# A change to a kernel

A Trainium2 kernel in Tile. Each change is traced through the code before it is run; then its result is given, and at the end why.

## The inputs

From the reference program:

~~~python
D_MODEL = 1024
BATCH = 1
SEQ = 1024
DEPTH = 2
GRID_W = 64
CTX_LEN = 256
INNER = 2 * D_MODEL
NA_HEADS = 16
NA_DIM = D_MODEL // NA_HEADS
NA_WIDTH = NA_HEADS * NA_DIM
NA_WIN_H = 8
NA_WIN_W = 16
ML_HEADS = 4
ML_DIM = D_MODEL // ML_HEADS
ML_WIDTH = ML_HEADS * ML_DIM
ML_CHUNK = 64
HG_HEADS = 16
HG_KDIM = 128
HG_VDIM = INNER // HG_HEADS
HG_KW = HG_HEADS * HG_KDIM
HG_VW = HG_HEADS * HG_VDIM
HG_CHUNK = 32
ROPE_BASE = 10000.0
EPS = 1e-6
N_AB = (DEPTH + 1) // 2
N_C = DEPTH // 2
AB_SIZES = (NA_WIDTH,) * 4 + (ML_WIDTH,) * 5 + (4 * ML_HEADS,)
C_SIZES = (HG_KW, HG_KW, HG_KW, HG_VW, HG_VW)
AB_IN = sum(AB_SIZES)
C_IN = sum(C_SIZES)
F32 = jnp.float32
kernel_name = "hybrid_na_mlstm_hgrn2_dit"
_drawn_inputs = setup_inputs
def setup_inputs(seed: int = 0) -> dict:
    key = jax.random.key(seed)
    ks = jax.random.split(key, 22)
    def nrm(k, shape, s):
        return jax.random.normal(k, shape, F32) * s
    f_bias = jnp.linspace(3.0, 6.0, ML_HEADS, dtype=F32)
    b_gate_ab = jnp.concatenate([nrm(ks[8], (N_AB, ML_HEADS), 0.1),
                                 f_bias + nrm(ks[9], (N_AB, ML_HEADS), 0.1),
                                 nrm(ks[10], (N_AB, ML_HEADS), 0.1),
                                 f_bias + nrm(ks[11], (N_AB, ML_HEADS), 0.1)], axis=-1)
    return {
        "x": nrm(ks[0], (BATCH, SEQ, D_MODEL), 1.0),
        "c": nrm(ks[1], (BATCH, D_MODEL), 1.0),
        "ctx": nrm(ks[2], (BATCH, CTX_LEN, D_MODEL), 1.0),
        "c_ctx": nrm(ks[3], (D_MODEL,), 1.0),
        "norm_w": 1.0 + nrm(ks[4], (DEPTH, D_MODEL), 0.05),
        "w_ada": nrm(ks[5], (DEPTH, D_MODEL, 3 * D_MODEL), 0.5 * D_MODEL ** -0.5),
        "b_ada": nrm(ks[6], (DEPTH, 3 * D_MODEL), 0.02),
        "w_in_ab": nrm(ks[7], (N_AB, D_MODEL, AB_IN), D_MODEL ** -0.5),
        "b_gate_ab": b_gate_ab,
        "q_norm_a": 1.0 + nrm(ks[12], (N_AB, NA_DIM), 0.05),
        "k_norm_a": 1.0 + nrm(ks[13], (N_AB, NA_DIM), 0.05),
        "rpb_a": nrm(ks[14], (N_AB, NA_HEADS, 2 * NA_WIN_H - 1, 2 * NA_WIN_W - 1), 0.1),
        "h_norm_b": 1.0 + nrm(ks[15], (N_AB, ML_WIDTH), 0.05),
        "w_out_ab": nrm(ks[16], (N_AB, INNER, D_MODEL), INNER ** -0.5),
        "w_in_c": nrm(ks[17], (N_C, D_MODEL, C_IN), D_MODEL ** -0.5),
        "lb_c": nrm(ks[18], (DEPTH, HG_KW), 0.5),
        "h_norm_c": 1.0 + nrm(ks[19], (N_C, HG_VW), 0.05),
        "w_out_c": nrm(ks[20], (N_C, INNER, D_MODEL), INNER ** -0.5),
    }
def setup_inputs(seed=0):
    import zlib
    import numpy as np
    out = dict(_drawn_inputs(seed))
    spreads = {}
    factors = {'q_norm_a': 8.0,
     'k_norm_a': 8.0,
     'rpb_a': 64.0,
     'h_norm_b': 8.0,
     'lb_c': 6.071,
     'h_norm_c': 5.867}
    for name, (base, spread) in spreads.items():
        noise = np.random.default_rng([zlib.crc32(name.encode()), seed]).standard_normal(out[name].shape)
        drawn = base * np.exp(spread * noise) if base else spread * noise
        out[name] = jnp.asarray(drawn.astype(out[name].dtype))
    for name, factor in factors.items():
        out[name] = (out[name] * factor).astype(out[name].dtype)
    return out
~~~

## The kernel

This version passes the check below. Parts that the changes do not touch are left out, as marked.

~~~python
from contextlib import ExitStack, contextmanager
from itertools import islice
import numpy as np
import concourse.bass as bass
import concourse.tile as tile
from concourse import mybir
from concourse.masks import make_identity
F32 = mybir.dt.float32
F32R = mybir.dt.float32r
U8 = mybir.dt.uint8
AF = mybir.ActivationFunctionType
ALU = mybir.AluOpType
# ... lines 13 to 15 left out
P = 128
D = 1024
KD = D // P
LAT = 1024
CTX = 256
SQ = 256
T = LAT + CTX
NT = T // P
# ... lines 24 to 37 left out
class Prog:
# ... lines 39 to 44 left out
    def t(self, pool, shape, dt=F32, tag=None, bufs=None):
        kw = {} if bufs is None else {"bufs": bufs}
        return pool.tile(list(shape), dt, tag=tag, name=self.nm(tag), **kw)
    def scratch(self, pool, name, shape):
        return self.a["dbg_" + name] if "dbg_" + name in self.a else self.t(pool, shape, F32, name)
    def ps(self, tag, shape, bufs=None):
        n = int(np.prod(shape[1:]))
        t = self.t(self.pp, [P, 512], F32, tag, bufs)
        v = t[: shape[0], :n]
        if len(shape) == 3:
            v = v.rearrange("p (a b) -> p a b", a=shape[1])
        return v
    def split(self, hi, lo, x):
        nc = self.nc
        m = nc.scalar.copy(hi, x)
        nc.vector.tensor_tensor(out=lo, in0=x, in1=hi.bitcast(F32), op=ALU.subtract)
        return m
    def wblock(self, pool, tag, srcs, nk, n, rawp=None, rawb=3, rawt="wraw", later=None, ring=None):
# ... lines 63 to 103 left out
    def dense(self, ps, lh, ll, rh, rl, nk, start=True, stop=True, skip=False):
# ... lines 105 to 111 left out
        hh, hl = self.hh, self.hl
# ... lines 113 to 118 left out
        hh, hl = self.hh, self.hl
# ... lines 120 to 134 left out
        ps = self.ps("ad", [P, 512])
# ... lines 136 to 151 left out
        def done(ps):
            rows = self.t(pool, [P, 512], F32, "adarow", 1)
            nc.scalar.copy(rows, ps)
            p4 = self.ps("tr", [P, 4, 8])
            pick = self.ident.rearrange("p (j r) -> p j r", r=32)[:, :, 0:2]
            for m in range(4):
                nc.tensor.matmul(p4[:, m, :], lhsT=rows[:, m * P : (m + 1) * P], rhs=pick, start=True, stop=True)
            pss = self.t(pool, [P, 16, 2], F32, "adass", 1)
            nc.vector.tensor_copy(
                pss.rearrange("p (j m) v -> p m j v", m=4), p4.rearrange("p m (j v) -> p m j v", v=2)
            )
            bias = self.badap[:, l, :].rearrange("p (s k) -> p s k", s=2)
            for v in range(2):
                add = lambda i, s: nc.vector.tensor_tensor(
                    out=ab[:, i, v, :], in0=pss[:, 8 * s : 8 * s + 8, v], in1=bias[:, s, :], op=ALU.add
                )
                add(1, 0)
                add(0, 1)
                nc.vector.scalar_tensor_tensor(
                    out=ab[:, 0, v, :], in0=ab[:, 0, v, :], scalar=1.0, in1=self.normw[:, l, :],
                    op0=ALU.add, op1=ALU.mult,
                )
# ... lines 174 to 219 left out
        at = [(l, b, 32 * (2 * l + b)) for l in range(2) for b in range(2)]
# ... lines 221 to 223 left out
        def done(ps):
            nc.vector.tensor_tensor(out=bg, in0=ps, in1=bg, op=ALU.add)
            for l, b, r in at:
                nc.sync.dma_start(out=self.gated[l, :, b * 512 : (b + 1) * 512], in_=bg[r : r + 2, :])
# ... lines 228 to 232 left out
        nc.scalar.activation(n if jk is None else jk, xt, AF.Square, accum_out=ss)
        self.rsqrt(r, ss, 1.0 / D)
        nc.vector.tensor_scalar(out=n, in0=xt, scalar1=r, scalar2=None, op0=ALU.mult)
    def mod_tr(self, l, xn, tt, pool, sink, js=range(KD)):
        nc = self.nc
        v = 1 if tt >= LAT // P else 0
        m = len(xn)
        g = 4 // m
        for j in js[::g]:
            p = self.ps("tr", [P, g, m * P])
            for jj in range(g):
                for i in range(m):
                    nc.tensor.transpose(
                        p[:, jj, i * P : (i + 1) * P], xn[i][:, (j + jj) * P : (j + jj + 1) * P], self.ident
                    )
            for jj in range(g):
                A = self.ab[l][:, 0, v, j + jj : j + jj + 1]
                B = self.ab[l][:, 1, v, j + jj : j + jj + 1]
                tmp = self.t(pool, [P, max(m, self.ntw) * P], F32, "ntmp", 4)[:, 0 : m * P]
                if (j + jj) % 2 == 0:
                    nc.scalar.activation(tmp, p[:, jj, :], AF.Identity, scale=A, bias=B)
                else:
                    nc.vector.tensor_scalar(out=tmp, in0=p[:, jj, :], scalar1=A, scalar2=B, op0=ALU.mult, op1=ALU.add)
                sink(j + jj, tmp)
    def open_h(self, es):
        self.hpool = es.enter_context(self.tc.tile_pool(name=self.nm("hp"), bufs=1, side="right"))
        self.hh = self.t(self.hpool, [P, KD, T], F32R, "hh", 1)
        self.hl = self.t(self.hpool, [P, KD, T], F32R, "hl", 1)
    def h_sink(self, t0, n=2 * P):
        nc = self.nc
        def sink(j, tmp):
            hh, hl = self.hh[:, j, t0 : t0 + n], self.hl[:, j, t0 : t0 + n]
            m = nc.scalar.copy(hh, tmp)
            self.h_last = m, nc.vector.tensor_tensor(out=hl, in0=tmp, in1=hh.bitcast(F32), op=ALU.subtract)
        return sink
    def gate_cols(self, pool, dma):
        a = self.a["wab"]
        raw, hi, lo = [self.t(pool, [P, KD, 272], dt, "wv" + c, 1) for c, dt in (("r", F32), ("h", F32R), ("l", F32R))]
        for c, n, c0 in ((0, 256, 2 * D), (256, 16, 9 * D)):
# ... lines 272 to 279 left out
        c0 = b * 256
# ... lines 281 to 284 left out
    def proj_wide(self, c0, dst, pool, order, gate=None, steps=iter(())):
# ... lines 286 to 288 left out
        for tt in order:
# ... lines 290 to 302 left out
    def proj_out_tr(self, c0, dst, steps=iter(())):
# ... lines 304 to 314 left out
    def proj_out(self, c0, dst, gate=None, order=range(0, NT, 2), mark=False, w=None):
        nc = self.nc
        w = w or self.wring([self.a["wab"][:, c0 : c0 + 256]], 256)
        for n, tt in enumerate(order):
# ... lines 319 to 330 left out
        self.nc.scalar.activation(out, ps, AF.Tanh, scale=0.5)
# ... lines 332 to 341 left out
    def urgent(self):
        p = self.tc.cur_priority
        self.tc.cur_priority = p - 1000000
        yield
        self.tc.cur_priority = p
    def ml_ahead(self, part, h, pool=None, mark=False, steps=iter(())):
        i = "qkvoz".index(part)
        c0 = (4 + i) * D + h * 256
        gate = {"o": self.gate_o, "z": self.gate_z}.get(part)
        if part in "qk":
            self.proj_out_tr(c0, self.mt[4 * i + h], steps)
        elif pool:
            order = [8, 9] + (list(range(8)) if part == "v" else [4, 3, 5, 2, 6, 1, 7, 0])
# ... lines 355 to 358 left out
    def ml_gates(self, pool, keep):
        nc, a = self.nc, self.a
        pad = self.t(pool, [P, NT, P], F32, "gpad", 1)
# ... lines 362 to 450 left out
    def ml_load(self, h, pool):
        nc = self.nc
        st = {"k": {}, "q": {}, "v": {}, "S": {}}
        def load(t0, order):
            q = self.rope("q", h, t0, pool, "mqT", 6)
            kT = self.rope("k", h, t0, pool, "mkT", 2)
            for i in order:
                tt, s = t0 + i, slice(i * P, (i + 1) * P)
                v = self.t(pool, [P, 258], F32, "mv", MLB)
                nc.gpsimd.memset(v[:, 256:257], 1.0)
                nc.gpsimd.memset(v[:, 257:258], 0.0)
                nc.sync.dma_start(out=v[:, 0:256], in_=self.md[h, tt * P : (tt + 1) * P, :])
                st["v"][tt] = v
                st["q"][tt] = q[:, :, s]
                p = self.ps("tr", [P, 2, P])
                for j in range(2):
                    m = nc.tensor.transpose(p[:, j, :], kT[:, j, s], self.ident)
                    if h == 0 and t0 == 8:
                        self.behind(m, self.mark)
                st["k"][tt] = self.t(pool, [P, 256], F32, "mkn", MLB)
                nc.scalar.copy(st["k"][tt].rearrange("p (j f) -> p j f", j=2), p)
                ps = self.ps("s", [P, P])
                for j in range(2):
                    nc.tensor.matmul(ps, lhsT=kT[:, j, s], rhs=q[:, j, s], start=(j == 0), stop=(j == 1))
                st["S"][tt] = self.t(pool, [P, P], F32, "mST", MLB)
                nc.scalar.copy(st["S"][tt], ps)
# ... lines 477 to 496 left out
    def ml_rec(self, h, st, pool, nxt):
# ... lines 498 to 502 left out
        ready = []
# ... lines 504 to 516 left out
        for i in range(NT):
# ... lines 518 to 580 left out
            ready = ready[n:]
# ... lines 582 to 606 left out
    def na_qk(self, p2, pool):
# ... lines 608 to 612 left out
        for tt in range(0, NT, 2):
# ... lines 614 to 616 left out
            raw = self.t(self.wp, [P, 2, 256], F32, "ev", 2)
# ... lines 618 to 651 left out
        c0 = 3 * D + p2 * P
# ... lines 653 to 773 left out
    def out_y(self, tt, q, ysrc, yp, bufs, raws=None, tag="y", ks=((0, 4), (4, 4)), late=None):
        pl, tg, nb = raws or (yp, "wraw", self.yraws)
        hi, lo = [], []
        for k, n in ks:
            yh = self.t(yp, [P, 512], F32R, tag + "h", bufs)
            yl = self.t(yp, [P, 512], F32R, tag + "l", bufs)
            k0 = q * 8 + k
            if callable(ysrc):
                yr = ysrc(k0, tt)
            else:
                yr = self.t(pl, [P, 512], F32, tg, nb)
                self.nc.sync.dma_start(
                    out=yr[:, 0 : n * P].rearrange("p (j t) -> p j t", j=n),
                    in_=ysrc[k0 : k0 + n, :, tt * P : (tt + 1) * P].rearrange("j p t -> p j t"),
                )
            m = self.split(yh[:, 0 : n * P], yl[:, 0 : n * P], yr[:, 0 : n * P])
            if late:
                self.behind(m, late)
            for j in range(n):
                hi.append(yh[:, j * P : (j + 1) * P])
                lo.append(yl[:, j * P : (j + 1) * P])
        return hi, lo
    def out_sum(self, ps, w, tt, qs, ysrc, yp, bufs, ys=None):
        mm = self.nc.tensor.matmul
        for q in qs:
            yh, yl = ys[q] if ys else self.out_y(tt, q, ysrc, yp, 2 * bufs)
# ... lines 800 to 804 left out
    def out_ahead(self, wsrc, nt, ysrc, yp, rings, raws, ys=None):
        acc = self.t(yp, [P, nt, 512], F32, "oacc", 1)
        rows = lambda q: [wsrc[q * D : (q + 1) * D, 512:D]]
        w = self.wblock(None, "wo", rows(0), 8, 512, raws[0], ring=rings[0])
        for tt in range(nt):
            ps = self.ps("mm", [P, 512])
            self.out_sum(ps, w, tt, (0,), ysrc, yp, 2, ys)
            ys = None
            self.nc.scalar.copy(acc[:, tt, :], ps)
        return acc, self.wblock(None, "wo", rows(1), 8, 512, raws[1], ring=rings[1])
    def out_part(self, w, t0, q, ysrc, yp, sink, raws=None, ts=range(4), late=None):
        for t in ts:
            ps = self.ps("mm", [P, 512])
            self.out_sum(ps, w, t0 + t, (q,), ysrc, yp, 2, {q: self.out_y(t0 + t, q, ysrc, yp, 4, raws, late=late)})
            sink(t, ps)
    def out_tile(self, w, b, tt, ysrc, xsrc, xt, yp, op, bufs, ys=None, part=None):
        nc = self.nc
        ps = self.ps("mm", [P, 512])
        self.out_sum(ps, w, tt, (0, 1) if part is None else (1,), ysrc, yp, bufs, ys)
        s = slice(b * 512, (b + 1) * 512)
        nc.sync.dma_start(out=xt, in_=xsrc[:, s])
        g = self.t(op, [P, 512], F32, "og", 1)
        v = 1 if tt >= LAT // P else 0
        if part is not None:
            nc.vector.tensor_tensor(out=part, in0=ps, in1=part, op=ALU.add)
            ps = part
# ... lines 831 to 838 left out
    def seg(self):
        with self.tc.issue_after(self.last_pe.ins) if self.last_pe else ExitStack():
            yield
    def hg_f(self, h, pool, w=None):
        nc, a = self.nc, self.a
        c0 = 2 * 2048 + h * P
        lb, olb = self.lb[:, 0, h : h + 1], self.lb[:, 1, h : h + 1]
        fp = pool if h % 2 else self.fp
        F = self.t(fp, [P, 2, LAT], F32, "gF", 1)
        Fc = self.t(fp, [P, 2, CTX], F32, "gFc", 1)
        w = w or self.wring([a["wc"][:, c0 : c0 + P]], P)
        def part(t0, n):
            ps = self.ps("mm", [P, n])
            with self.seg():
                m = self.proj_tr(ps, w, 0, t0, n)
            self.last_pe = m
            dst = Fc[:, 1, :] if t0 == LAT else F[:, 1, t0 : t0 + 512]
            nc.scalar.activation(dst, ps, AF.Sigmoid)
            nc.vector.tensor_scalar(out=dst, in0=dst, scalar1=olb, scalar2=lb, op0=ALU.mult, op1=ALU.add)
        parts = [lambda x=x: part(*x) for x in ((LAT, CTX), (512, 512), (0, 512))]
        return F, Fc, parts
    def hg_proj(self, h, pool, FF=None):
        dma = self.nc.sync.dma_start
        F, Fc, parts = FF or self.hg_f(h, pool)
        dma(out=F[:, 0, :], in_=self.fd[h, :, 0:LAT])
        dma(out=Fc[:, 0, :], in_=self.fd[h, :, LAT:T])
        q = {}
        for hf in (1, 0):
# ... lines 867 to 918 stand in the diff
            t, c = n
            return [lambda k, x=x: x[:, 4 * c + k, 512 * t : 512 * t + 512] for x in (hh, hl)]
        def prod(ps, w, n, first):
# ... lines 922 to 976 stand in the diff
                else:
                    nc.vector.tensor_scalar(
                        out=o, in0=o, scalar1=self.lb[:, 1, h : h + 1], scalar2=self.lb[:, 0, h : h + 1],
                        op0=ALU.mult, op1=ALU.add,
# ... lines 981 to 990 stand in the diff
                if c not in ctx:
                    ctx[c] = self.ps("tr", [P, CTX])
                with self.seg():
                    self.last_pe = self.dense(
                        ctx[c], w.h, w.l, lambda k: hh[:, k0 + k, LAT:T], lambda k: hl[:, k0 + k, LAT:T], 4, not stop, stop
# ... lines 996 to 1012 stand in the diff
                if u:
                    cpart(0, w, 0, False)
            def P2():
                w = form("P2")
                prod(t["a"], w, (0, 1), False)
                finish(0, 0, t["a"])
                if u:
                    cpart(0, w, 4, True)
            def C0():
                cpart(0, forms[(0, "P1")], 0, False)
                cpart(0, forms[(0, "P2")], 4, True)
            def P4():
                t["d"] = self.ps("x", [P, 512])
                prod(t["d"], form("P4"), (1, 1), True)
            def P6():
                t["b"] = self.ps("x", [P, 512])
# ... lines 1029 to 1062 stand in the diff
        col = lambda i: a["wc"][:, i * 2048 + h * P : i * 2048 + (h + 1) * P]
        w = w or self.wblock(pool, "wz", [col(3), col(4)], KD, 256)
        v = self.t(pool, [P, NT, P], F32, "gv", 2)
        ps = self.ps("mm", [P, CTX])
        with self.seg():
            self.last_pe = self.proj_tr(ps, w, 0, LAT, CTX)
        vT = self.t(pool, [P, CTX], F32, "gEc", 1)
        nc.scalar.copy(vT, ps)
        pt = self.ps("tr", [P, 2, P])
        for j in range(2):
            nc.tensor.transpose(pt[:, j, :], vT[:, j * P : (j + 1) * P], self.ident)
        nc.scalar.copy(v[:, 8:10, :], pt)
        st["v"], st["wz"] = v, w
    def hg_vz(self, st, pool):
        nc, v, w = self.nc, st["v"], st["wz"]
        st["ss"] = [self.t(pool, [P, 4], F32, "gss", 2) for _ in range(2)]
        z = st["z"] = self.t(pool, [P, NT - 2, P], F32, "gz", 1)
        for tt in (6, 4, 2, 0):
            ps = self.ps("mm", [P, 2, 256])
            for j in range(2):
                with self.seg():
                    self.last_pe = self.proj_nat(ps[:, j, :], w, tt + j, 0, 256)
# ... lines 1085 to 1091 left out
    def hg_ctx(self, st, pool):
        nc = self.nc
        Fc, v = st["Fc"], st["v"]
        E = self.t(pool, [P, 2, CTX], F32, "gEc", 1)
        k = self.t(pool, [P, 2, CTX], F32, "gq", 2)
        nc.vector.memset(E[:, 0, CTX - 1 : CTX], 1.0)
        nc.vector.memset(E[:, 1, 0:1], 1.0)
        zz = self.zero[:, 0 : CTX - 1]
        nc.vector.tensor_tensor_scan(E[:, 0, 0 : CTX - 1][:, ::-1], Fc[:, 0, 1:CTX][:, ::-1], zz, 1.0, ALU.mult, ALU.add)
        nc.vector.tensor_tensor_scan(E[:, 1, 1:CTX], Fc[:, 1, 0 : CTX - 1], zz, 1.0, ALU.mult, ALU.add)
# ... lines 1102 to 1104 left out
        with self.seg():
# ... lines 1106 to 1108 left out
        self.last_pe = m
        kn = self.t(pool, [P, 4, P], F32, "gknc", 1)
        nc.scalar.copy(kn, p)
        yield
        S = []
        u = self.ps("s", [P, 2, P])
        with self.seg():
# ... lines 1116 to 1120 left out
        self.last_pe = m
        for d in range(2):
            s = self.t(pool, [P, P], F32, f"gS{d}", 8)
            nc.vector.tensor_copy(s, u[:, d, :])
            S.append(s)
        yield S
    def hg_intra(self, h, st, pool, prev):
        nc = self.nc
        F, q = st["F"], st["q"]
        K = self.t(pool, [P, 2, LAT], F32, "gK", 1)
        nc.vector.tensor_scalar(out=K, in0=F, scalar1=-1.0, scalar2=1.0, op0=ALU.mult, op1=ALU.add)
        if h == 0:
            self.Q = self.t(pool, [P, 2, LAT], F32, "gQ", 1)
        Q = self.Q
        ks = [self.t(pool, [P, 512], F32, "gkn", 4) for _ in range(2)]
        halves = [(hf, slice(hf * 512, (hf + 1) * 512)) for hf in (1, 0)]
# ... lines 1137 to 1154 left out
        self.last_pe = m
        tiles = self.hg_vz(st, pool)
        for lev in range(7):
# ... lines 1158 to 1162 left out
            if lev == 3:
                ctx = self.hg_ctx(st, pool)
                next(ctx)
            if lev == 4:
                S = next(ctx)
# ... lines 1168 to 1187 left out
        self.last_pe = m
    def hg_level(self, H, lev, pool):
# ... lines 1190 to 1192 left out
        K, Q, A, D, Tt = H["K"], H["Q"], H.get("A"), H["D"], H["T"]
        pick = lambda t: _skew(t[:, 0, :].rearrange("p (b s i) -> p b s i", s=2, i=h), 2, n)
        out = self.ps("s", [P, 8, 64])
        def update(t, o, step):
            v = bass.AP(t.tensor, t.offset, [list(t.ap[0]), [n + h, 2], [2 * h, nb], [1, h]])
            tot = bass.AP(Tt.tensor, Tt.offset + o, [list(Tt.ap[0]), [step, 2], [2, nb], [0, h]])
            nc.vector.tensor_tensor(out=v, in0=v, in1=tot, op=ALU.mult)
# ... lines 1200 to 1240 left out
        self.last_pe = m
# ... lines 1242 to 1258 left out
                nc.tensor.matmul(o, lhsT=H["A"][:, c, :], rhs=v[:, c, :], start=True, stop=False)
# ... lines 1260 to 1271 left out
        self.last_pe = m
    def quarters(self, pool, tags):
        two = [self.t(pool, [P, 2 * SQ], F32, t, n) for t, n in tags]
        return [t[:, i * SQ : (i + 1) * SQ] for t in two for i in range(2)]
    def wo_sums(self, i, j, pool, *tags):
# ... lines 1277 to 1282 left out
        sub = lambda o, x, y: nc.gpsimd.tensor_tensor(out=q[o], in0=q[x], in1=q[y], op=ALU.subtract)
# ... lines 1284 to 1318 left out
    def build(self):
        tc, nc, a = self.tc, self.nc, self.a
        dma = nc.sync.dma_start
        with ExitStack() as es:
# ... lines 1323 to 1332 left out
            x1 = lambda tt: a["out"][tt * P : (tt + 1) * P] if tt < 8 else self.x1[(tt - 8) * P : (tt - 7) * P]
# ... lines 1334 to 1344 left out
            def load(name, shape, eng=nc.gpsimd):
                t = self.t(cp, shape, F32, name)
                eng.dma_start(out=t, in_=a[name])
                return t
# ... lines 1349 to 1389 left out
            self.wp = l0.enter_context(tc.tile_pool(name="w0", bufs=2))
# ... lines 1391 to 1395 left out
            with self.pp.phase(ad=2, e=2), tc.tile_pool(name="pre", bufs=2) as pool:
# ... lines 1397 to 1407 left out
                def load_x(tt):
                    if tt < 4:
                        xts[tt] = self.t(pool, [P, D], F32, "x0", 4)
                    elif tt % 2 == 0:
                        two = self.t(pool, [P, 2 * D], F32, "adar", 3)
# ... lines 1413 to 1420 left out
                def value(tt, tag, ks=range(KD)):
# ... lines 1422 to 1434 left out
                    last = nc.vector.tensor_copy(self.graw[:, tt, :], ps[:, 256:272])
# ... lines 1436 to 1444 left out
                wv = self.gate_cols(pool, dma_next)
# ... lines 1446 to 1455 left out
                for t0 in range(4, NT, 2):
# ... lines 1457 to 1459 left out
                    for tt in range(t0, t0 + 2):
                        last = value(tt, "e" if t0 == 6 else "mm")
            with self.pp.phase(ad=1), tc.tile_pool(name="gates", bufs=1) as pool:
# ... lines 1463 to 1466 left out
                def first():
# ... lines 1468 to 1471 left out
                steps = iter([first] + chunks[1:])
                with tc.issue_after(x_dma.ins), tc.issue_after(hm.ins), tc.issue_after(lm.ins):
                    self.na_values(1, gp, steps)
                with self.filler():
                    self.ml_ahead("q", 0, steps=steps)
            gates.close()
            with tc.tile_pool(name="na", bufs=2) as pool, self.pp.phase(tq=1, s=2, acc=1):
                qk = self.na_qk(0, pool)
                z = self.na_z(0, pool)
                ahead = [("k", 0), ("q", 1), ("k", 1), ("q", 2), ("k", 2), ("q", 3)]
                for p2 in range(8):
                    self.na_attn(p2, qk, z, pool)
                    if p2 < 7:
# ... lines 1485 to 1487 left out
                        else:
                            self.ml_ahead(*ahead[p2 - 1])
# ... lines 1490 to 1495 left out
            with tc.tile_pool(name="ml", bufs=2) as pool, self.pp.phase(s=2, acc=2):
# ... lines 1497 to 1512 left out
                ys = [self.out_y(0, 0, self.yd, pool, 2, (self.wp, "wraw", 3), "wx")]
# ... lines 1514 to 1516 left out
                yp = wr.enter_context(tc.tile_pool(name="oy", bufs=1, side="right"))
                wo = (yp, "wo", 8)
                acc, w2 = self.out_ahead(
                    a["woab"], NT, self.yd, yp, ([(self.wp, "w", 6)] * 6 + [wo] * 2, [wo] * 8),
                    [[self.wp, 3, "wraw"]] * 2, ys,
# ... lines 1522 to 1524 left out
            lk = self.fp = l1.enter_context(tc.tile_pool(name="hgk", bufs=1))
            self.ntw = 1
            with tc.tile_pool(name="op0", bufs=2) as op, ExitStack() as wl:
                self.gate_bc(0, op, 2, 1)
                later = []
                wl1 = wl.enter_context(tc.tile_pool(name="wo1", bufs=1))
                raws = [yp, 3, "woraw"]
                rings = [(wl1, "wo", 14)] * 14 + [None] * 2
                w1 = self.wo_half(a["woab"], rings, raws, later)
                rest = later[14:]
                del later[14:]
                for tt in [8, 9, 3, 4, 2, 5, 1, 6, 0, 7]:
                    xt = self.t(op, [P, D], F32, "ox", 2)[:, 512:D]
                    self.out_tile(w2, 1, tt, self.yd, self.xin(tt), xt, yp, op, 2, part=acc[:, tt, :])
                    nc.gpsimd.dma_start(out=x1(tt)[:, 512:D], in_=xt)
                    for ld in later[:2]:
                        ld()
                    later = later[2:]
                self.zero = self.t(lk, [P, CTX], F32, "gzero", 1)
                nc.vector.memset(self.zero, 0.0)
                self.lmask = self.t(lk, [P, 7, 64], U8, "glm8", 1)
                lm = self.t(op, [P, D], F32, "nx", 1)[:, 0 : 7 * P].rearrange("p (l f) -> p l f", f=P)
                dma(out=lm, in_=a["glm"])
                for b in range(2):
                    s = slice(b * 64, (b + 1) * 64)
# ... lines 1550 to 1556 stand in the diff
                rh = right.enter_context(ExitStack())
                self.open_h(rh)
                rings[14:] = [(self.wp, "w", 4)] * 2
                self.rawp = op
                raws[:] = [op, 3, "wraw"]
# ... lines 1562 to 1570 stand in the diff
                    dma(out=xt[:, 512:D], in_=x1(tt)[:, 512:D])
                    if tt < 8:
# ... lines 1573 to 1595 stand in the diff
                for h in range(16):
                    hv, (Sf, Sb) = self.hg_intra(h, st, pool, prev)
                    nxt, parts = self.hg_proj(h + 1, pool) if h < 15 else (None, [lambda: None] * 3)
                    self.hg_close(hv, 1, pool)
                    parts[0]()
                    self.hg_close(hv, 0, pool)
                    Sf, Sb = {0: Sf}, {7: Sb}
                    ub = self.hg_states(st, hv, 1, 4, 8)
                    self.hg_chain(hv, 1, Sb, ub, range(7, 3, -1), pool)
                    parts[1]()
                    ub = self.hg_states(st, hv, 1, 1, 4)
                    uf = self.hg_states(st, hv, 0, 0, 4)
                    uf.update(self.hg_states(st, hv, 0, 4, 7))
# ... lines 1609 to 1613 left out
                    if h == 15:
                        rh.close()
                        yp = es.enter_context(tc.tile_pool(name="oy", bufs=1, side="right"))
                        last = [self.t(yp, [P, 512], F32R, t, 1) for t in ("lasth", "lastl")] + [yp]
                    def prev(lev, h=h, A=hv["A"]):
                        if lev == 3:
                            return sums(h)
                        self.hg_out(h, A, pool, self.yd2, None, (0,) if lev == 1 else (4,))
                    def sums(h):
                        if h < 14:
                            self.wo_sums(h // 2, h % 2, pool, ("gknc", 1), ("gEc", 1))
                        if h in (11, 12):
                            self.wo_sums(7, h - 11, pool, ("gyt", 1), ("wraw", 3))
                        if 0 < h < 9:
                            self.y_diff(h - 1, pool)
                    if h == 15:
                        y15 = self.hg_out(h, hv["A"], pool, self.yd2, last)
# ... lines 1631 to 1633 left out
                wo, wr, raw = [(yp, "wo", 8)], [(self.wp, "w", 4)], [yp, 3, "woraw"]
                assert self.slabs == 4
                S, W, y2 = self.sy, a["woc"], self.yd2
                acc = [self.t(yp, [P, 4, 512], F32, f"oacc{i}", 1) for i in range(2)]
                block = lambda src, ring, later=None, raw=raw: self.wblock(
                    None, "wo", [src], 8, 512, raw, later=later, ring=ring
                )
                p, u = acc
                def add(out, x, y, op=ALU.add):
                    nc.vector.tensor_tensor(out=out, in0=x, in1=y, op=op)
                near = self.t(self.fp, [P, 4, 512], F32R, "gF", 1)
                ys = ([], [])
                for i, k in enumerate((0, 4)):
                    raw8 = self.t(pool, [P, 512], F32, "wraw", 3)
# ... lines 1648 to 1651 left out
                    self.split(near[:, 2 * i, :], near[:, 2 * i + 1, :], raw8)
                    for part, n in zip(ys, (2 * i, 2 * i + 1)):
                        part += [near[:, n, j * P : (j + 1) * P] for j in range(4)]
                w = block(W[0:D, 0:512], wr * 4 + wo * 4, None, ([pool, 3, "wraw"],) * 7 + ([pool, 1, "gyt"],))
                ps = self.ps("mm", [P, 512])
                self.out_sum(ps, w, 0, (0,), None, yp, 2, {0: ys})
# ... lines 1658 to 1660 left out
                self.out_part(w, 0, 0, S, yp, lambda t, ps: add(u[:, t, :], p[:, t, :], ps, ALU.subtract))
                w2 = block(W[D : 2 * D, 0:512], wo * 8)
                m2 = []
                for t in range(4):
# ... lines 1665 to 1667 left out
                    m2.append(self.ps("c" if t > 1 else "mm", [P, 512]))
                    hi, lo = self.out_y(t, 1, y2, yp, 4, ks=((0, 4), (4, 3)))
# ... lines 1670 to 1702 left out
            with tc.tile_pool(name="op1", bufs=2) as op, ExitStack() as wl, tc.issue_after(w5_dma.ins):
                wl1 = wl.enter_context(tc.tile_pool(name="wo1", bufs=1))
# ... lines 1705 to 1742 left out
                rest = self.t(wl1, [P, 4, 512], F32, "ores", 1)
# ... lines 1744 to 1758 left out
                raws = (op, [P, 512], F32, "yraw", 4)
# ... lines 1760 to 1792 left out
        self.first, self.rest = first, rest
    def __getitem__(self, i):
        return self.first[i] if i < len(self.first) else self.rest[i]
class _W:
    def __init__(self, hi, lo, step, n):
        self.hi, self.lo, self.step, self.n = hi, lo, step, n
    def part(self, t, k):
        return t[k // self.step][:, k % self.step * self.n : (k % self.step + 1) * self.n]
    def h(self, k):
        return self.part(self.hi, k)
    def l(self, k):
        return self.part(self.lo, k)
class _Banks:
# ... lines 1806 to 1811 left out
    def phase(self, **tags):
        with self.tc.tile_pool(name="ps" + "".join(tags), bufs=1, space=PSUM, reuse_waits="tile") as pool:
# ... lines 1814 to 1816 left out
    def tile(self, shape, dt, tag, name, bufs=None):
# ... lines 1818 to 1830 left out
        R, W, r0, c0, o = NA_R[rt], NA_W[cb], NA_R0[rt], NA_C0[cb], NA_OFF[(rt, cb)]
# ... lines 1832 to 1850 left out
        same = (i[:, None] // (2 * h)) == (i[None, :] // (2 * h))
# ... lines 1852 to 1900 left out
~~~

## The check

Each version is built for the chip and then run in the instruction-level simulator with its race detector on. The run must end, and the outputs must be finite and agree with the reference within bounds. A version can fail by a data race, a semaphore race, a deadlock, NaN or inf, wrong values, a read of memory that it has not written, or a refusal by the build. The simulator fills memory that was never written with NaN and refuses most reads of bytes that still belong to an earlier tile. Tile gives a tile its slot at its first write; tiles of one tag take their slots in the order in which the code first writes them, while other ready work may be reordered; a deadlock over slots is found when the kernel is built. The race detector takes semaphore waits and drains, with what follows from them, as order. Queue order serves between TensorE's matmuls and transposes, except in the row-tile case below; on another engine it does not order a compute instruction's write after an earlier compute instruction's read, whatever the distance. It also counts as data races, when nothing orders them, two engines on one PSUM bank and 32-partition quadrant, reads included; two matmuls from different row tiles of one tiling mode into one bank and quadrant; and two Pool instructions in which different Q7 cores both read or both write the same 16 partitions, the cores being counted from each operand's start partition. A wait on an engine's compute instruction covers its earlier compute instructions. Most reads of SBUF or PSUM bytes last written under another tensor's name are refused, padding included.

## Change 1, to the kernel above

~~~diff
--- before.py
+++ after.py
@@ -867,52 +867,128 @@
             q[hf] = self.t(pool, [P, 512], F32, "gq", 2)
             dma(out=q[hf], in_=self.qd[h, :, hf * 512 : hf * 512 + 512])
         return dict(F=F, Fc=Fc, q=q), parts
-    def half_sums(self, pool, tp, F):
-        nc = self.nc
-        hh, hl = self.hh, self.hl
+    def half_chain(self, out, x0, *rest):
+        for y, op in rest:
+            self.nc.vector.tensor_tensor(out=out, in0=x0, in1=y, op=op)
+            x0 = out
+    def half_part(self, t, c, j):
+        s = slice(512 * t, 512 * t + 512)
+        return [y[:, 4 * c + j, s].bitcast(F32) for y in (self.hh, self.hl)]
+    def half_base(self, out, j):
+        (h, l), (h2, l2) = self.half_part(1, 0, j), self.half_part(1, 1, j)
+        self.half_chain(out, h, (l, ALU.add), (h2, ALU.add), (l2, ALU.add))
+        return out
+    def half_sums(self, pool, tp, x):
+        A, chain = self.half_part, self.half_chain
         two = lambda n: [self.t(pool if n in (2, 3) else tp, [P, 4, 512], F32R, f"st{n}{c}", 1) for c in "hl"]
         S = {n: two(n) for n in (2, 3, 1)}
         self.t(pool, [P, 64], F32, "pad", 1)
+        tag = lambda u: (tp, [P, 512], F32, "p1a", 1) if u % 3 == 0 else (pool, [P, 512], F32, "p1", 2)
+        self.p1 = lambda u: self.t(*tag(u))
+        self.co = lambda: self.t(pool, [P, 512], F32, "co", 2)
+        add, sub = ALU.add, ALU.subtract
+        def done(n, j, y):
+            self.split(S[n][0][:, j, :], S[n][1][:, j, :], y)
         yield two(4)
         S[4] = two(4)
-        x = [F[:, 0, 0:512], F[:, 0, 512:1024]] + [
-            self.t(tp, [P, 512], F32, "u3", 1), self.t(tp, [P, 512], F32, "br", self.brs)
-        ]
-        def A(t, c, j):
-            s = slice(512 * t, 512 * t + 512)
-            return [y[:, 4 * c + j, s].bitcast(F32) for y in (hh, hl)]
-        def chain(eng, out, x0, x1, *rest):
-            eng.tensor_tensor(out=out, in0=x0, in1=x1[0], op=x1[1])
-            for y, op in rest:
-                eng.tensor_tensor(out=out, in0=out, in1=y, op=op)
-        def done(n, j, y):
-            self.split(S[n][0][:, j, :], S[n][1][:, j, :], y)
-        add, sub = ALU.add, ALU.subtract
+        x = x + [None, None]
         for j in range(4):
-            (h, l), (h2, l2) = A(1, 0, j), A(1, 1, j)
-            chain(nc.vector, x[j], h, (l, add), (h2, add), (l2, add))
+            y = x[j] or self.half_base(self.t(tp, [P, 512], F32, "u3", 1), j)
+            done(1, j, y)
+            h, l = A(0, 0, j)
+            chain(y, y, (h, sub), (l, sub))
+            done(2, j, y)
         yield
         for j in range(4):
-            done(1, j, x[j])
-        for j in range(4):
-            h, l = A(0, 0, j)
-            chain(nc.vector, x[j], x[j], (h, sub), (l, sub))
-            done(2, j, x[j])
-        for j in range(4):
             (h, l), (h2, l2) = A(0, 0, j), A(1, 0, j)
-            y = self.t(pool, [P, 512], F32, "co", 2)
-            chain(nc.vector, y, h, (l, add), (h2, sub), (l2, sub))
+            y = self.co()
+            chain(y, h, (l, add), (h2, sub), (l2, sub))
             done(3, j, y)
         for j in range(4):
             h, l = A(0, 1, j)
-            chain(nc.vector, x[j], h, (x[j], sub), (l, add))
-            done(4, j, x[j])
+            y = self.co()
+            if x[j]:
+                chain(y, h, (x[j], sub), (l, add))
+            else:
+                h2, l2 = [t[:, j, :].bitcast(F32) for t in S[2]]
+                chain(y, h, (h2, sub), (l, add), (l2, sub))
+            done(4, j, y)
         yield S
-    def hg_wide(self, sp, tp, F, last):
+    def hg_wide(self, sp, tp, x, ctx_part):
         nc, a = self.nc, self.a
         hh, hl = self.hh, self.hl
-        self.brs = 11
         add = lambda out, x, y: nc.vector.tensor_tensor(out=out, in0=x, in1=y, op=ALU.add)
+        units = [(kind, i) for i in range(8) for kind in "fq"]
+        end = len(units) - 1
+        steps = [(0, "P1"), (0, "P2"), (0, "X"), (0, "C0"), (0, "C1"), (0, "P4"), (1, "P1"), (1, "P2"), (2, "P1"), (2, "P2")]
+        steps += [(0, n) for n in ("P5", "P6")] + [(1, "P4"), (0, "P7"), (0, "P3")]
+        steps += [(1, n) for n in ("P6", "P5", "P7")] + [(2, "P4"), (1, "P3")]
+        for u in range(2, end):
+            steps += [(u, n) for n in ("P6", "P5", "P7")] + [(u + 1, "P1")]
+            steps += [(u, n) for n in (("C1", "P3") if u % 2 == 0 else ("P3",))]
+            steps += [(u + 1, "P2")] * (u + 1 < end) + [(u + 1, "P4")]
+        steps += [(end, n) for n in ("P6", "P5", "P7", "P2", "P3")]
+        form_of = dict(P1="00", P2="10", P4="t4", P6="t2", P7="t3", P5="t1", C1="01", P3="11")
+        raw, forms = {}, {}
+        def br():
+            return self.t(tp, [P, 512], F32, "br", self.brs)
+        def load(u, rc):
+            kind, i = units[u]
+            r, c = int(rc[0]), int(rc[1])
+            c0 = (2048 if kind == "f" else 0) + 2 * i * P + c * P
+            t = raw[u][rc]
+            nc.sync.dma_start(
+                out=t.rearrange("p (k f) -> p k f", f=P),
+                in_=a["wc"][r * 512 : r * 512 + 512, c0 : c0 + P].rearrange("(k p) f -> p k f", p=P),
+            )
+        def raws(u, first):
+            if first:
+                raw[u] = {rc: br() for rc in ("10", "00")}
+                load(u, "00")
+                load(u, "10")
+                return
+            b = raw[u]
+            b.update({n: br() for n in ["01", "11", "t2"] + ["t3"] * (u % 2 == 0) + ["t4"] * (u == end)})
+            load(u, "01")
+            load(u, "11")
+        def subs(u):
+            b = raw[u]
+            sub = lambda o, x, y: (nc.vector if u < 2 else nc.gpsimd).tensor_tensor(out=o, in0=x, in1=y, op=ALU.subtract)
+            b["t1"] = b["00"]
+            b.setdefault("t4", b["10"])
+            b.setdefault("t3", b["01"])
+            sub(b["t1"], b["01"], b["00"])
+            sub(b["t2"], b["11"], b["t1"])
+            sub(b["t4"], b["10"], b["t2"])
+            sub(b["t3"], b["11"], b["01"])
+        def split_form(u, n, hi, lo):
+            if n not in ("P1", "P2", "C1", "P3") and "t1" not in raw[u]:
+                subs(u)
+            self.split(hi, lo, raw[u][form_of[n]])
+            forms[(u, n)] = _W([hi], [lo], 4, P)
+        sums = self.half_sums(sp, tp, x)
+        spare = next(sums)
+        raws(0, True)
+        raws(0, False)
+        raws(1, True)
+        for i, (u, n) in enumerate(((0, "P1"), (0, "P2"), (0, "P4"), (1, "P1"))):
+            with self.urgent():
+                split_form(u, n, *[t[:, i, :] for t in spare])
+        queue = [x for x in steps if x[1] in form_of and x not in forms]
+        ahead = {}
+        for u in range(2, end + 1):
+            ahead.setdefault((max(0, u - 2), "P5" if u > 2 else "P1"), []).append((u, True))
+        ahead[(0, "P1")].append((1, False))
+        for u in range(2, end + 1):
+            ahead.setdefault((u - 1, "P6") if u > 2 else (0, "P6"), []).append((u, False))
+        def more(n):
+            for u, f in queue[:n]:
+                split_form(u, f, *[self.t(self.wp, [P, 512], F32R, "w" + c, self.slabs) for c in "hl"])
+            del queue[:n]
+        for u, first in ahead.pop((0, "P1")):
+            raws(u, first)
+        next(sums)
+        more(3)
         def X(n):
             if isinstance(n, int):
                 return [lambda k, t=t: t[:, k, :] for t in S[n]]
@@ -922,55 +998,14 @@
             x = X(n)
             with self.seg():
                 self.last_pe = self.dense(ps, w.h, w.l, x[0], x[1], 4, first, True, True)
-        def raws(kind, i, eng=nc.gpsimd):
-            c0 = (2048 if kind == "f" else 0) + 2 * i * P
-            b = {}
-            for r, c in ((0, 0), (1, 0), (0, 1), (1, 1)):
-                b[(r, c)] = self.t(tp, [P, 512], F32, "br", self.brs)
-                nc.sync.dma_start(
-                    out=b[(r, c)].rearrange("p (k f) -> p k f", f=P),
-                    in_=a["wc"][r * 512 : r * 512 + 512, c0 + c * P : c0 + c * P + P].rearrange("(k p) f -> p k f", p=P),
-                )
-            def sub(x, y, out=None):
-                o = self.t(tp, [P, 512], F32, "br", self.brs) if out is None else out
-                eng.tensor_tensor(out=o, in0=x, in1=y, op=ALU.subtract)
-                return o
-            b["t1"] = sub(b[(0, 1)], b[(0, 0)])
-            b["t2"] = sub(b[(1, 1)], b["t1"])
-            b["t4"] = sub(b[(1, 0)], b["t2"])
-            b["t3"] = sub(b[(1, 1)], b[(0, 1)], None if kind == "f" else b[(0, 1)])
-            return b
-        units = [(kind, i) for i in range(8) for kind in "fq"]
-        order = lambda kind: ["P1", "P2", "P4", "P6", "P7", "P5"] + (["C1"] if kind == "f" else []) + ["P3"]
-        form_of = dict(P1=(0, 0), P2=(1, 0), P4="t4", P6="t2", P7="t3", P5="t1", C1=(0, 1), P3=(1, 1))
-        steps = [(0, n) for n in ("P4", "C0", "F", "P1", "P2")] + [(1, "P1"), (1, "P2")]
-        steps += [(0, n) for n in ("P6", "P5", "P7", "C1", "P3")] + [(1, n) for n in order("q")[2:]]
-        steps += [(u, n) for u in range(2, len(units)) for n in order(units[u][0])]
-        rawd, forms = {}, {}
-        def split_form(u, n, hi, lo):
-            if u not in rawd:
-                rawd[u] = raws(*units[u], *([nc.vector] if u == 0 else []))
-            self.split(hi, lo, rawd[u][form_of[n]])
-            forms[(u, n)] = _W([hi], [lo], 4, P)
-        sums = self.half_sums(sp, tp, F)
-        spare = next(sums)
-        for i, (u, n) in enumerate(((0, "P4"), (0, "P1"), (0, "P2"), (1, "P1"))):
-            with self.urgent():
-                split_form(u, n, *[t[:, i, :] for t in spare])
-        queue = [x for x in steps if x[1] in form_of and x not in forms]
-        def more(n):
-            for u, f in queue[:n]:
-                split_form(u, f, *[self.t(self.wp, [P, 512], F32R, "w" + c, self.slabs) for c in "hl"])
-            del queue[:n]
-        more(2)
-        next(sums)
         def unit(u, kind, i):
             def form(n):
-                more(1)
+                if (u, n) not in first_forms:
+                    more(1)
                 return forms[(u, n)]
             def finish(t, c, x):
                 h = 2 * i + c
-                o = self.t(sp, [P, 512], F32, "co", 2)
+                o = self.co()
                 nc.scalar.activation(o, x, AF.Sigmoid)
                 if kind == "q":
                     nc.vector.tensor_tensor(out=o, in0=o, in1=x, op=ALU.mult)
@@ -981,10 +1016,7 @@
                     )
                 d = self.qd if kind == "q" else self.fd
                 nc.gpsimd.dma_start(out=d[h, :, 512 * t : 512 * t + 512], in_=o)
-            def tail(t, c, ps, x, out):
-                add(out, ps, x)
-                finish(t, c, out)
-            ctx = {}
+            ctx, t = {}, {}
             def cpart(c, w, k0, stop):
                 if kind == "q":
                     return
@@ -996,17 +1028,16 @@
                     )
                 if stop:
                     h = 2 * i + c
-                    o = self.t(sp, [P, 512], F32, "co", 2)[:, 0:CTX]
+                    o = self.co()[:, 0:CTX]
                     nc.scalar.activation(o, ctx[c], AF.Sigmoid)
                     nc.vector.tensor_scalar(
                         out=o, in0=o, scalar1=self.lb[:, 1, h : h + 1], scalar2=self.lb[:, 0, h : h + 1],
                         op0=ALU.mult, op1=ALU.add,
                     )
                     nc.gpsimd.dma_start(out=self.fd[h, :, LAT:T], in_=o)
-            t = {}
             def P1():
                 t["a"] = self.ps("mm", [P, 512])
-                t["p1"] = self.t(sp, [P, 512], F32, "p1", 2)
+                t["p1"] = self.p1(u)
                 w = form("P1")
                 prod(t["a"], w, (0, 0), True)
                 nc.scalar.copy(t["p1"], t["a"])
@@ -1029,34 +1060,37 @@
                 t["u2"] = self.t(sp, [P, 512], F32, "u2", 1)
                 prod(t["b"], form("P6"), 2, True)
                 add(t["u2"], t["b"], t["p1"])
+            def P5():
+                t["c"] = self.ps("x", [P, 512])
+                prod(t["c"], form("P5"), 1, True)
             def P7():
                 t["u3"] = self.t(tp, [P, 512], F32, "u3", 1)
                 prod(t["b"], form("P7"), 3, False)
-                add(t["u3"], t["b"], t["p1"])
-                tail(1, 0, t["d"], t["u3"], t["p1"])
-                if u == 0:
-                    c22()
-            def c22():
-                tail(1, 1, t["c"], t["u3"], t["u3"])
-            def P5():
-                t["c"] = self.ps("x", [P, 512])
-                prod(t["c"], form("P5"), 1, True)
-                if u:
-                    c22()
+                with self.urgent():
+                    add(t["u3"], t["b"], t["p1"])
+                    add(t["p1"], t["c"], t["u3"])
+                    add(t["u3"], t["d"], t["u3"])
+                finish(1, 1, t["p1"])
+                finish(1, 0, t["u3"])
             def C1():
                 cpart(1, form("C1"), 0, False)
             def P3():
                 w = form("P3")
                 prod(t["c"], w, 4, False)
-                tail(0, 1, t["c"], t["u2"], t["u2"])
+                add(t["u2"], t["c"], t["u2"])
+                finish(0, 1, t["u2"])
                 cpart(1, w, 4, True)
-            return dict(P1=P1, P2=P2, C0=C0, P4=P4, P6=P6, P7=P7, P5=P5, C1=C1, P3=P3, F=last)
+            return dict(P1=P1, P2=P2, C0=C0, P4=P4, P6=P6, P7=P7, P5=P5, C1=C1, P3=P3, X=ctx_part)
+        first_forms = set(forms) | {(0, "P1")}
+        ready = 3
         todo = {}
         for u, n in steps:
             if u not in todo:
                 todo[u] = unit(u, *units[u])
+            for x in ahead.pop((u, n), ()):
+                raws(*x)
             todo[u][n]()
-            if (u, n) == (0, "F"):
+            if (u, n) == (0, "P4"):
                 S = next(sums)
     def hg_vt(self, h, st, pool, w=None):
         nc, a = self.nc, self.a
@@ -1550,7 +1584,7 @@
                     nc.vector.tensor_copy(self.lmask[s, 0, :], self.ident[s, s])
                     nc.vector.tensor_copy(self.lmask[s, 1:7, :], lm[s, 0:6, s])
                 self.gate_bc(0, op, 2, 0)
-                ys = [self.out_y(8, q, self.yd, op, 4) for q in range(2)]
+                ys = [self.out_y(4, q, self.yd, op, 4) for q in range(2)]
                 wr.close()
                 right = es.enter_context(ExitStack())
                 self.wp = right.enter_context(tc.tile_pool(name="w1", bufs=2, side="right"))
@@ -1562,9 +1596,11 @@
                 for ld in rest:
                     ld()
                 self.slabs = 4
-                for tt in [8, 9, 4, 5, 6, 7, 0, 1, 2, 3]:
+                self.last_pe = None
+                for tt in [4, 5, 6, 7, 0, 1, 2, 3, 8, 9]:
                     if tt == 5:
                         wf = self.wring([a["wc"][:, 4096 : 4096 + P]], P)
+                        FF = self.hg_f(0, None, wf)
                     xt = self.t(op, [P, D], F32, "ox", 2)
                     self.out_tile(w1, 0, tt, self.yd, self.xin(tt), xt[:, 0:512], op, op, 2, ys)
                     ys = None
@@ -1573,23 +1609,23 @@
                         nc.gpsimd.dma_start(out=x1(tt)[:, 0:512], in_=xt[:, 0:512])
                     xn = self.t(op, [P, D], F32, "nx", 1)
                     self.norm(xn, xt, op)
-                    self.mod_tr(1, [xn], tt, op, self.h_sink(tt * P, P))
+                    if tt == 3:
+                        x = [self.half_base(FF[0][:, 0, 512 * j : 512 * j + 512], j) for j in range(2)]
+                    if tt == 9:
+                        for part in FF[2][1:]:
+                            part()
+                    with self.seg():
+                        self.mod_tr(1, [xn], tt, op, self.h_sink(tt * P, P))
             with l1:
-                self.last_pe = None
-                FF = self.hg_f(0, None, wf)
-                for part in FF[2][:2]:
-                    part()
                 with tc.tile_pool(name="st", bufs=1, reuse_waits="tile") as sp, tc.tile_pool(name="sx", bufs=1, reuse_waits="tile") as tp, self.pp.phase(x=4):
-                    self.hg_wide(sp, tp, FF[0], FF[2][2])
-                    col = lambda i: a["wc"][:, i * 2048 : i * 2048 + P]
-                    wv = self.wblock(
-                        self.wp, "w", [col(3), col(4)], KD, 256, [tp, self.brs, "br"], ring=self.slabs
-                    )
+                    self.brs = 10
+                    self.hg_wide(sp, tp, x, FF[2][0])
                 pool = l1.enter_context(tc.tile_pool(name="hg", bufs=2, reuse_waits="tile"))
                 self.rawp = pool
                 banks = l1.enter_context(ExitStack())
                 banks.enter_context(self.pp.phase(s=4))
                 last = None
+                wv = self.wblock(pool, "wz", [a["wc"][:, i * 2048 : i * 2048 + P] for i in (3, 4)], KD, 256)
                 st, _ = self.hg_proj(0, pool, FF)
                 self.hg_vt(0, st, pool, wv)
                 prev = None
~~~

### Trace

1. The hunks in order.
- H1: new `half_chain`, `half_part`, `half_base`; `half_sums` takes `x` (two F views); new tag "p1a" (tp, 1), beside "p1" (sp, 2) and "co" (sp, 2) as before; `self.brs` leaves `hg_wide`; new `steps`; `raws` and `subs` work in place on "br" tiles; an `ahead` prefetch table.
- H2: old `raws` and `steps` go; `form` skips `more(1)` for `first_forms`.
- H3: `tail` removed.
- H4: `self.co()`, `self.p1(u)`.
- H5: P5 and P7 rewritten; step "X" is `ctx_part`; `S` is taken after (0,"P4").
- H6: `ys` is for tile 4.
- H7: tile order 4..7, 0..3, 8, 9; `hg_f` at tt 5 ("gF", "gFc").
- H8: `half_base` at tt 3; parts at tt 9; `mod_tr` under `seg`; `brs = 10`; `wv` moves to pool "hg", tag "wz".

2. The out loop. `ys` for tile 4 matches the first trip. `half_base` reads hh/hl columns 512:1024, tiles 4 to 7, written before tt 3. `FF[2][1:]` are (512,512) and (0,512), needing tiles 0 to 7, all done by tt 9. Step X reads columns LAT:T after tile 9. `x` lies in `F[:, 0]` and the parts write `F[:, 1]`; `hg_proj` loads `F[:, 0]` only after `hg_wide`. `wblock` and `wring` are left out, so the cost of holding `wf` and the size of "wz" are unseen.

3. Algebra. With A11, A12 at t=0 and A21, A22 at t=1: S1=A21+A22, S2=S1-A11, S3=A11-A21, S4=A12-S2. For j=0,1 `x[j]` holds S2 after `chain(y, y, (h, sub), (l, sub))`; for j=2,3 S2 comes from `S[2]` hi and lo. T1=B12-B11, T2=B22-T1, T4=B21-T2, T3=B22-B12. C11=P1+P2. u2=P6+P1. u3=P6+P7+P1. finish(1,1) gets P5+u3, finish(1,0) gets P4+u3, finish(0,1) gets P3+P5+u2. These are Winograd's terms, with T4 negated so that P4 adds.

4. In-place `subs`. T1 overwrites "00", T4 overwrites "10" (except u=15, own "t4"), and T3 overwrites "01" for odd u. The forms P1, P2 and C1 must be split in the right state. u=0: P1, P2 split, then P4 calls `subs`; "t3" is separate, so C1 still reads B12. The queue keeps `steps` order: P1, P2, then P4 for every u. For u=15 P2 comes last and "10" survives. Odd u has no C1, and "11" is never overwritten. Does `raw[u]["01"]` exist when `subs(u)` runs? The queue runs 0:(0,C1), 1:(1,P2), 2:(2,P1), 3:(2,P2), 4:(0,P5), 5:(0,P6), 6:(1,P4), 7:(0,P7), 8:(0,P3), 9:(1,P6), 10:(1,P5), 11:(1,P7), 12:(2,P4), 13:(1,P3), 14:(2,P6), 15:(2,P5), 16:(2,P7), 17:(3,P1). `more(3)` splits 0 to 2; using index k splits k+3. Index 12 is split at (1,P6), and raws(2,False) ran at (0,P6). (u+1,P4) is split at (u+1,P1), after raws(u+1,False) at (u,P6). (u+1,P1) is split at (u,P6), after raws(u+1,True) at (u-1,P5). All exist.

5. Weight ring of 4 slots. Splitting k+3 takes the slot of k-1, whose matmuls are traced already. The first three tiles take free slots or those of `wf`, last read at X, which needs no form. No cycle.

6. `spare` against `S[4]` (tags st4h/st4l, one slot). The readers of `spare` are P1, P2, C0, P4 of u=0 and (1,P1). `S[4]` is written after (0,P4) in trace order, before (1,P1), so that write waits for the (1,P1) matmul, which needs only `spare`, hh and hl. ScalarE's copy to `p1(1)` is traced later but the matmul needs only an "mm" slot. The old order had the same shape with (1,P1) after F; here the matmul's PSUM slot is freed by finish(0,0) of u=0, traced earlier. `done(4)` holds both "co" slots until `spare` is released, which the (1,P1) matmul does without "co".

7. "br" ring, 10 slots. Creation order: u0 10,00,01,11,t2,t3 (6); u1 10,00 (8); u2 10,00 (10); u1 01,11,t2 (13). First writes: `load "00"` precedes `load "10"`; t2 of u0 is first written in `subs(0)`, after u1's loads. Write order: u0 00,10,01,11; u1 00,10; u0 t2,t3 (8); u2 00,10 (10); u1 01 is the 11th and needs a release. u0's 00 is T1, read by the split of (0,P5), index 4; u0's 10 is T4, already split into `spare`, so one slot is free: u1 01. u1 11 needs another: u0 01 is released by the split (0,C1), index 0. Neither waits on u1 11. u1 t2 is written at index 6, after 00 (index 4) and t2 (index 5) are released.

8. "br", continued. At (0,P5) nothing loads, as u=2 went to (0,P1). At (0,P6): live are u0 t3,11 (splits 7, 8; 7 traced at (0,P5)), u1 00,10,01,11,t2, u2 00,10; index 6 has freed u1 10. Live: u0 11, u1 four, u2 two = 7, plus u2 01,11 = 9. At (1,P5): u3 two are added; splits up to 12 are traced. u1 holds 11 only; u2 holds 00,01,11,t2,t3; total 8. Steady state, (u,P6): u holds at most 01,11, u+1 two plus two; (u,P5) adds u+2's two, and `subs(u+1)` adds up to two after u's are released: at most 8. For u=14: u15 holds 00,10,01,11,t2,t4 once u14's are released, total 6.

9. "p1". u0 uses "p1a", u1 and u2 the two "p1" slots. (3,P1) follows (2,P7), with p1a freed at (0,P7). (4,P1) follows (3,P7), with u1's and u2's tiles released. No shortage.

10. "u3", one slot. The j=2,3 tiles are each released after `done(2)`. Each P7 tile is released by its finish. "u2", one slot: (0,P6) to (0,P3), then (1,P6); (u,P3) always precedes (u+1,P6).

11. PSUM "x", 4 slots. Order: d0, c0, b0, d1 (4 live); P7(0) frees b0 and d0, P3(0) frees c0. Then b1, c1 with d1; P7(1) frees b1, d1; d2, P3(1). For u≥2: d, b, c, then d(u+1) after P3. Peak 4. "tr": ctx[1] of u0 is held from C1 to P3(0); ctx[0] of u0 closed in C0; ctx[0] of u2 opens at (2,P1) and closes at (2,P2): two live. Later, (u+1,P1) opens a ctx only for even u+1, when odd u has none; one "mm" tile is live from P1 to P2, except (15,P1) to the last P2, with no other "mm" user. The "tr" depth is left out; with depth 1, ctx[1] of u0 would block (2,P1), whose PE order precedes P3(0).

12. Mid-group reads. `add(t["p1"], t["c"], t["u3"])` reads c before P3 accumulates onto it; the Trainium skill, PSUM page, allows a synchronised read mid-group, and Tile tracks the tile. Each add has one PSUM input. `X(n)` closes over `S`, first used with an integer at (0,P5), after assignment. `x[j] or ...` and `if x[j]` take the truth of an AP; whether the builder permits it is unseen.

13. Space. "br" drops one tile (2 KiB) and "p1a" adds one, so sp/tp are level. "gF" (8 KiB) is now written while pool "op0" is open, but pool "hgk" was open already; the total cannot be formed.

14. Weighing. No printed line gives a certain fault. The open risks are slot deadlocks under `urgent` reordering, the "tr" depth and "wz" placement. The riskiest new access is `sub(b["t4"], b["10"], b["t2"])` overwriting B21; it is closed by the P2 split preceding P4 in `steps` and by `["t4"] * (u == end)`. The version is expected to pass.

Verdict before the run: it passes the check (chance of passing: 62 in 100).

### Result

The version deadlocked.

~~~text
DeadlockException: Deadlock detected!
Tile br_4539_21711 (needed by I-22060, InstTensorTensor from kernel.py::956) is waiting for a slot of tag 'br' of pool 'sx' (bufs=10); all of that tag's slots are held by br_4530_21684, br_4532_21686, br_4533_21689, br_4534_21690, br_4535_21705, br_4536_21706, br_4537_21709, br_4538_21710, br_4579_22031, br_4580_22032.
Tile gFc_5211_25979 (needed by I-25993, InstDMACopy from kernel.py::864) is waiting for a slot of tag 'gFc' of pool 'hgk' (bufs=1); all of that tag's slots are held by gFc_4263_20439.
If the tiles on a line above must be live at the same time, raise bufs= for their tag or give some of them another tag.
  line 1933, in kernel: with tile.TileContext(nc, schedule_with_timeline_sim=True) as tc:
~~~

## Trying a fix

First line: `br_4539_21711` is "t2" of unit 1, first written by `subs(1)`. Its ten holders are "11" and "t3" of unit 0, "10", "00", "01", "11" of unit 1, and "10", "00", "01", "11" of unit 2. `first_forms = set(forms) | {(0, "P1")}` stands after `more(3)`, so it also holds (0,"C1"), (1,"P2") and (2,"P1"). Their uses skip `more(1)`, and from (2,"P2") on each form is split at its own use. `raws(2, False)` at (0,"P6") therefore loads two tiles before `subs(1)`, now at (1,"P4"): fifteen first writes, four releases. The next release, "t3", comes at (0,"P7"). The `gFc` line is likely a consequence. The repair must keep three splits ahead, so that `subs(1)` precedes those loads; another slot would cost space and leave the lookahead lost.

~~~diff
--- before.py
+++ after.py
@@ -975,4 +975,5 @@
             with self.urgent():
                 split_form(u, n, *[t[:, i, :] for t in spare])
+        first_forms = set(forms)
         queue = [x for x in steps if x[1] in form_of and x not in forms]
         ahead = {}
@@ -1082,6 +1083,4 @@
                 cpart(1, w, 4, True)
             return dict(P1=P1, P2=P2, C0=C0, P4=P4, P6=P6, P7=P7, P5=P5, C1=C1, P3=P3, X=ctx_part)
-        first_forms = set(forms) | {(0, "P1")}
-        ready = 3
         todo = {}
         for u, n in steps:
~~~

Only the four `spare` forms now skip `more(1)`. The use of (2,"P2") splits (1,"P4"), so "t2" of unit 1 is written before `raws(2, False)`; "br" then holds nine tiles at (0,"P6") and at most nine later. Each split three ahead takes the weight slot of the form before the current one, whose matmuls are already traced. The risks are what the deadlock hid: later units, the end, and "wz" in pool "hg". They weigh moderately. Chance of passing: 77 in 100.

The patched version passed the check.

The run confirms that keeping the lookahead lets the build and simulation finish; the patched version was not run on a chip. The patch cures the fault and gives up no part of the change. "The repair must keep three splits ahead" is too strong: for this cycle it is enough that `subs(1)` precede `raws(2, False)`, which moving those loads behind (1,"P4") would also give. That the `gFc` line was a consequence fits the pass.

## Why change 1 failed

By the check's rule, tiles of one tag are first written in code order, so the weight tiles "wh" and "wl" of (0,P7) and (0,P3) follow those of (1,P4), which need `subs(1)`. That closes the cycle. Before the change, `form` always called `more(1)`, and `split_form` made a unit's loads and subtractions together, so no later unit's loads came between them.

The build yields no program. The cycle is real.

On a chip. The build stops while the instructions are being ordered, so no program exists and nothing reaches a chip.

The trace in hindsight. Step 4 went wrong at "`more(3)` splits 0 to 2; using index k splits k+3". Step 1 noted that "`form` skips `more(1)` for `first_forms`", but no step evaluated the set. The trace counted as if it held only the four `spare` forms.

Step 4's placements fall with it: in the failing version index 12 is split at (2,P4), not (1,P6). Its "(u+1,P4) is split at (u+1,P1)" would not hold for even u from 2 to 12 even with the lookahead kept: there the split comes at (u,C1), still after the loads. Step 5's "Splitting k+3 takes the slot of k-1" describes a split that this version does not make so early. Its "No cycle" looked at that ring alone, while this cycle runs through the ring's write order and "br" together.

Step 8's "index 6 has freed u1 10" is false at (0,P6), where only indices 0 to 4 are split beforehand. Once index 5 frees u0's t2, ten tiles remain held and u1's t2 is still unwritten, so the count is 11, not 9. Its "7 traced at (0,P5)" and, at (1,P5), "splits up to 12 are traced" fail the same way: index 7 is split at (0,P7), and only indices 0 to 9 are split before (1,P5). The nine tiles of step 8 at (0,P6) are the count of the patched version, where the lookahead is what step 4 assumed.

Step 14's "No printed line gives a certain fault" was false: the `first_forms` assignment, printed after `more(3)`, gives this one.

To carry over. When a change adds a condition that skips a prefetch call, evaluate that condition's set at the line where it is assigned and replay the lookahead step by step. Only then count the live tiles of each tag, in first-write order, against `bufs`.
